# A change to a kernel

A Trainium2 kernel in raw Bass. Each change is traced through the code before it is run; then its result is given, and at the end why.

## The inputs

From the reference program:

~~~python
D_MODEL = 1024
BATCH = 1
SEQ = 128
DEPTH = 2
DEC_BATCH = 1
DEC_SEQ = 512
PAST_LEN = 128
GRID_W = 64
HEAD_DIM = 64
N_GROUPS = 4
GROUP_WIDTH = D_MODEL // N_GROUPS
N_HEADS = GROUP_WIDTH // HEAD_DIM
D_FF = ((8 * D_MODEL // 3 + 255) // 256) * 256
N_MOD = 9
GLA_RANK = 16
GLA_TAU = 16.0
CHUNK = 64
Q_BLOCK = 128
NA_KH = 8
NA_KW = 16
NA_QC = 16
NA_KCB = NA_QC + NA_KW
ROPE_BASE = 10000.0
EPS = 1e-6
SPLIT_SIZES = (GROUP_WIDTH,) * 4 + (2 * GLA_RANK,) + (GROUP_WIDTH,) * 3 + (GROUP_WIDTH,) * 4 + (2 * N_HEADS, 2 * N_HEADS) + (GROUP_WIDTH,) * 4
N_IN = sum(SPLIT_SIZES)
SPLIT_POINTS = tuple(int(s) for s in np.cumsum(SPLIT_SIZES)[:-1])
kernel_name = 'hybrid_diffusion_step'
~~~

The reference program's inputs, by name, type and shape:

~~~text
x_prompt: float32 [1, 128, 1024]
x_sample: float32 [1, 512, 1024]
cache_na_k: float32 [1, 2, 4, 128, 64]
cache_na_v: float32 [1, 2, 4, 128, 64]
state_gla: float32 [1, 2, 2, 4, 64, 64]
state_mlstm_C: float32 [1, 2, 2, 4, 64, 64]
state_mlstm_n: float32 [1, 2, 2, 4, 64]
state_mlstm_m: float32 [1, 2, 2, 4]
state_ret: float32 [1, 2, 2, 4, 64, 64]
c: float32 [1, 1024]
c_ctx: float32 [1024]
w_mod: float32 [2, 1024, 9216]
b_mod: float32 [2, 9216]
norm_w: float32 [2, 6, 1024]
ffn_w1: float32 [2, 2, 1024, 2816]
ffn_w3: float32 [2, 2, 1024, 2816]
ffn_w2: float32 [2, 2, 2816, 1024]
w_in: float32 [2, 1024, 3888]
w_out: float32 [2, 1024, 1024]
gla_w_a2: float32 [2, 2, 16, 256]
gla_b_a: float32 [2, 2, 256]
gla_norm_w: float32 [2, 64]
na_rpb: float32 [2, 4, 15, 31]
mlstm_b_i: float32 [2, 2, 4]
mlstm_b_f: float32 [2, 2, 4]
ret_decay: float32 [2, 2, 4]
ret_norm_w: float32 [2, 64]
~~~

## The kernel

This version passes the check below. Parts that the changes do not touch are left out, as marked.

~~~python
import concourse.bass as bass
from concourse import mybir
from contextlib import ExitStack
FP = mybir.dt.float32
FR = mybir.dt.float32r
ALU = mybir.AluOpType
ACT = mybir.ActivationFunctionType
AXX = mybir.AxisListType.X
P = 128
DM = 1024
KT = DM // P
SEQ, DEC = 128, 512
NTOK = SEQ + DEC
NT = NTOK // P
HALF = NTOK // 2
DEPTH = 2
FF = 2816
FT = FF // P
HD = 64
NH = 4
GW = NH * HD
EPS = 1e-6
BANK = 512
GF_T = FT // 2
SLOTS = 2
SLOT_W = 2 * DM
QSCALE = HD ** -0.5
TAU = 16.0
NEG = -1e30
ROWS, GRID_W, WIN = DEC // 64, 64, 16
SW = 2 * (HD + 1)
MOD_U = 3 * KT // 2
# ... lines 33 to 37 left out
U_D = U_A + 4
U_B = U_D + 4
# ... lines 40 to 62 left out
def build(nc, I, O):
    ctx = ExitStack()
    with ctx:
        def sb(name, words):
            return ctx.enter_context(nc.sbuf_tensor(name, [P, words], FP))
# ... lines 68 to 80 left out
        rstd = sb("rstd", NTOK)
        small = sb("small", 256)
        def split_sb(name, words):
            return ctx.enter_context(nc.sbuf_tensor(name, [P, 2, words], FR))
        h2 = split_sb("h2", KT * NTOK)[:, :, :].rearrange("p s (k n) -> p s k n", k=KT)
        w_split = [split_sb(f"wsplit{i}", SLOT_W) for i in range(SLOTS)]
        ARENA_W = 20736
        arena_at = -(-nc.sbuf_base // 32) * 32
        arena = sb("arena", ARENA_W)
        a2 = nc.alloc_sbuf_tensor_at("hidden", [P, 2, GF_T * NTOK], FR, offset=arena_at)[:, :, :]\
            .rearrange("p s (k n) -> p s k n", k=GF_T)
        ps = ctx.enter_context(nc.psum_tensor("ps", [P, 8 * BANK], FP))
# ... lines 93 to 95 left out
        def W(name, parts=P):
            a, w = PARAMS[name]
            return par[0:parts, a:a + w]
        def area(a, w):
            return arena[:, a:a + w]
        def tiles(ap, n):
            return ap.rearrange("p (t n) -> p t n", t=n)
        sqb = area(2 * GF_T * NTOK, NTOK)
        mrow = area(2 * GF_T * NTOK + NTOK, 256)
        yT = tiles(area(ARENA_W - KT * NTOK, KT * NTOK), KT)
        OT = tiles(area(0, 1280), NT)
        FM = tiles(area(1280, 2560), 4)
        TM0 = 3840
        T0 = TM0 + 5140
# ... lines 110 to 125 left out
        kTok = area(TM0 + 2580, 1280)
        ktC = area(TM0 + 3860, 1280)
        Wk = area(T0 + 3624, 1280)
        Bk = area(TM0 + 2560, 1280)
        QM = tiles(area(TM0, 1280), 2)
        KM = tiles(area(T0 + 4904, 1280), 2)
        wa2 = area(TM0 + 3840, 4 * P)
        Va = area(ARENA_W - 2560, 1280)
        Ga = area(TM0 + 1280, 1280)
        RQK = tiles(area(ARENA_W - 5120, 2560), NT)
        rot1 = tiles(area(TM0, 2560), NT)
        rot2 = tiles(area(T0, 2560), NT)
        Vd = area(TM0 + 2560, 1280)
        Gd = area(TM0 + 3840, 1280)
        ktD = area(T0 + 5160, 1280)
# ... lines 141 to 147 stand in the diff
        ident, ones = C("ident"), C("ones")
        causal = C("causal").rearrange("p (z i) -> p z i", z=2)
        anti = C("anti").rearrange("p (z i) -> p z i", z=2)
# ... lines 151 to 163 left out
        acc_add = sem("acc_add")
# ... lines 165 to 171 left out
        na_out = sem("na_out")
        m_out = sem("m_out")
        unit_done = sem("unit_done")
        unit_evac = sem("unit_evac")
        par_loaded = sem("par_loaded")
        mod_ready = sem("mod_ready")
        sq_ready = sem("sq_ready")
# ... lines 179 to 229 left out
        UD = lambda n: n + 1 + SLOTS
        EV = lambda n: n + 1 + 2
# ... lines 232 to 234 left out
        half = lambda n: (n % 2) * 4 * BANK
        G_C, G_A, G_D = 0, 1, 2
        CAT_TURNS = range(5, 11)
        R = lambda g, z, t: (g * 2 + z) * NT + t + 1
# ... lines 239 to 260 left out
        with nc.Fori(0, DEPTH) as l:
            with nc.Block() as block:
                @block.sync
                def _(sp):
                    sp.dma_start(par[:, :], I["par"][l]).then_inc(par_loaded, 16)
                    def load(n, words, src, i=0, du=2, ds=2):
                        if n - SLOTS in SPLIT:
                            sp.wait_ge(split_done, i * ds + SD(n - SLOTS))
                        else:
                            sp.wait_ge(unit_done, i * du + UD(n - SLOTS))
                        sp.dma_start(slot_ap(n, words), src).then_inc(loaded[slot(n)], 16)
# ... lines 272 to 306 left out
                def _(pool):
                    def split(n, words, i=0, du=2):
                        pool.wait_ge(loaded[slot(n)], i * (8 * du) + use(n))
                        k = SPLIT.index(n)
                        if k >= SLOTS:
                            pool.wait_ge(unit_done, i * du + UD(SPLIT[k - SLOTS]))
                        pool.sem_inc(split_begun, 1)
                        w, src = split_ap(n, words), slot_ap(n, words)
                        nc.gpsimd.tensor_scalar(w[:, 0], src, 1.0, 1.0, ALU.mult, ALU.mult).then_inc(pool_hi, 1)
# ... lines 316 to 339 left out
                def _(pe):
                    mm = pe.matmul
                    pe.sem_inc(unit_done, SLOTS)
                    def claim(n, i=0, du=2):
                        pe.wait_ge(split_done, i * 2 + SD(n))
                        pe.wait_ge(unit_evac, i * du + (n + 1))
                        return half(n)
                    def three_pass(out, w, x, first, last):
                        mm(out, w[0], x[0], start=first, stop=False)
                        mm(out, w[0], x[1], start=False, stop=False)
                        return mm(out, w[1], x[0], start=False, stop=last)
                    def mod(n, i=0, du=2):
                        pe.wait_ge(loaded[slot(n)], i * (8 * du) + use(n))
                        pe.wait_ge(unit_evac, i * du + (n + 1))
                        w = tiles(slot_ap(n, SLOT_W), KT)
                        for k in range(KT):
                            last = mm(ps[0:2, half(n):half(n) + 256], cond[:, k, :], w[:, k, :],
                                      start=k == 0, stop=k == KT - 1)
                        last.then_inc(unit_done, 1)
                    def mod_turn(n, q, i=0):
                        pe.wait_ge(mrow_ready, i + (q + 1))
                        pe.sem_inc(turn_begun, 1)
                        for m in range(2):
                            c = half(n) + BANK + 2 * m
                            last = pe.transpose(ps[:, c:c + 2], mrow[0:2, m * P:(m + 1) * P], ident[0:2, 0:2])
# ... lines 365 to 378 stand in the diff
                        last.then_inc(ss_done, 1)
                        if fill:
                            fill()
                        pe.wait_ge(rstd_ready, v + 1)
                    def feature_major(base, w, x, cols=P, between=None, need=None):
                        nk = w.shape[2]
                        for a in range(2):
                            for k in range(nk):
                                if need and a == 0:
                                    need(k)
                                last = three_pass(ps[0:cols, base + a * BANK:base + a * BANK + HALF],
                                                  (w[:, 0, k, :], w[:, 1, k, :]),
                                                  [x[:, p, k, a * HALF:(a + 1) * HALF] for p in range(2)],
# ... lines 392 to 395 left out
                    def first_products(s, base, blocks):
# ... lines 397 to 404 left out
                        last.then_inc(unit_done, 1)
# ... lines 406 to 408 left out
                    def up(n, i=0, du=2, between=None):
# ... lines 410 to 414 left out
                        feature_major(base + 2 * BANK, value, h2).then_inc(unit_done, 1)
                    def down(n, i=0, between=None, need=None):
                        base = claim(n, i)
                        w = split_ap(n, GF_T * P).rearrange("p s (f c) -> p s f c", f=GF_T)
                        feature_major(base, w, a2, between=between, need=need).then_inc(unit_done, 1)
# ... lines 420 to 456 left out
                    def features(n, need=None):
# ... lines 458 to 461 left out
                        last.then_inc(unit_done, 1)
                    def tokens(n):
# ... lines 464 to 470 left out
                        last.then_inc(unit_done, 1)
# ... lines 472 to 477 left out
                    def scan_group(g, z, k2, q2, qi, kt, v, vw):
# ... lines 479 to 486 left out
                        def scores(t):
# ... lines 488 to 496 left out
                            for f, a in HEADS:
                                rows = slice(a * HD, (a + 1) * HD)
# ... lines 499 to 553 left out
                    pe.wait_ge(unit_evac, EV(U_C + 3))
# ... lines 555 to 558 left out
                    pe.wait_ge(unit_evac, EV(U_A))
# ... lines 560 to 582 left out
                    pe.wait_ge(unit_evac, EV(U_A + 3))
                    pe.wait_ge(wa2_loaded, 16)
                    for z in range(2):
# ... lines 586 to 594 left out
                        pe.wait_ge(unit_evac, EV(U_D + z))
# ... lines 596 to 606 left out
                    pe.wait_ge(unit_evac, EV(U_D + 3))
# ... lines 608 to 615 left out
                    for z in range(2):
# ... lines 617 to 619 left out
                        scan_group(G_D, z, FM[:, 2:4, :], FM[:, 0:2, :], QD, tiles(ktD, NT), tiles(Vd, NT), HD)
                    pe.wait_ge(ot_done, R(G_D, 1, NT - 1))
                    features(U_B)
# ... lines 623 to 630 stand in the diff
                        t, h = b // NH, b % NH
                        f, a = HEADS[h]
                        if b >= 2:
# ... lines 634 to 645 stand in the diff
                        if b:
                            pe.wait_ge(na_ptc, b)
                        for j in range(1 if b < NH else NT):
                            last = tr(4 * BANK + j * P, SB[b % 2][:, j * P:(j + 1) * P])
                        last.then_inc(na_pt, 1)
                    def na_values(b):
# ... lines 652 to 656 left out
                        o = (6 + b % 2) * BANK
                        for j in range(n):
                            v = vb[:, 0, :] if t == 0 else vb[:, 1 + j, :] if j < NT - 1 else vc
# ... lines 660 to 667 stand in the diff
                            na_scores(b + 2)
                        na_values(b)
                    pe.wait_ge(na_oc, NT * NH)
# ... lines 671 to 681 left out
                def _(act):
# ... lines 683 to 686 left out
                    def norm(v, n0, per):
                        for k in range(KT):
                            if v % 2 == 0:
                                if v:
                                    act.wait_ge(x_ready, KT * (v // 2 - 1) + k + 1)
                                last = fn(yT[:, k, :], xT[:, k, :], ACT.Square)
# ... lines 693 to 699 stand in the diff
                                act.drain()
                                if k == 0:
                                    act.wait_ge(mod_ready, v // 2 + 1)
                                for c, cols in enumerate((slice(0, SEQ), slice(SEQ, NTOK))):
                                    last = fn(yT[:, k, cols], yT[:, k, cols], ACT.Copy,
                                              scale=gg_all[:, v // 2, k, c:c + 1])
# ... lines 706 to 708 left out
                        fn(halves(rstd[:, :]), acc(2 * BANK), ACT.Ln, scale=1.0 / DM, bias=eps)
                        act.drain()
                        fn(rstd[:, :], rstd[:, :], ACT.Exp, scale=-0.5).then_inc(rstd_ready, 1)
                    def modulate(s):
                        for k in range(KT):
                            act.wait_ge(hmul_ready, KT * s + k + 1)
                            for c, cols in enumerate((slice(0, SEQ), slice(SEQ, NTOK))):
                                last = fn(h2[:, 0, k, cols], yT[:, k, cols], ACT.Identity,
                                          bias=modS[:, 3 * KT * s + k, c:c + 1])
                            last.then_inc(h_hi, 1)
                    def ffn(s, j):
                        def one(n, i2, f, count, per):
                            act.wait_ge(a_lo, i2 * per + (count + 1))
                            act.wait_ge(unit_done, i2 * 2 + UD(n))
                            fn(halves(rstd[:, :]), acc(half(n)), ACT.Silu).then_inc(silu_done, 1)
                            act.wait_ge(unit_evac, i2 * 2 + EV(n))
# ... lines 725 to 731 stand in the diff
                            n = U_FFN[s] + grp * GRP_U[s]
                            c = j * FT + grp * GF_T
                            hi = a2[:, 0].rearrange("p k n -> p (k n)")
                            if s == 0:
                                with act.Fori(0, GF_T) as i:
                                    one(n + 1, i, hi[:, bass.ds(i * NTOK, NTOK)], c, 1)
                            else:
                                with act.Fori(0, GF_T // 2) as i:
                                    for u in range(2):
                                        one(n + u, i, hi[:, bass.ds(i * (2 * NTOK) + u * NTOK, NTOK)], c + u, 2)
                                one(n + GF_T - 1, 0, a2[:, 0, GF_T - 1, :], c + GF_T - 1, 0)
                    def three(dst, base):
                        for a in (0, 512, 1024):
                            w = min(512, 1280 - a)
                            last = fn(dst[:, a:a + w], ps[:, base + a:base + a + w], ACT.Copy)
                        return last
                    def softplus(buf, n):
                        act.drain()
                        fn(buf, buf, ACT.Exp, scale=-1.0)
                        act.drain()
                        return fn(buf, buf, ACT.Ln, bias=1.0)
                    def head_rstd(c):
# ... lines 754 to 756 left out
                        act.drain()
                        fn(small[:, 64:84], small[:, 64:84], ACT.Exp, scale=-0.5).then_inc(nrm_out, 1)
# ... lines 759 to 765 left out
                    def evac(n, dst, scale=1.0):
                        act.wait_ge(unit_done, UD(n))
                        act.wait_ge(unit_evac, EV(n - 1))
                        fn(dst, tiles(ps[:, half(n):half(n) + NT * GW], NT), ACT.Copy, scale=scale)\
                            .then_inc(unit_evac, 1)
                    def state_in(g, z):
# ... lines 772 to 774 left out
                        src = I["st_c"][l, z] if g == G_C else I["st_ad"][l, 0 if g == G_A else 1, z]
                        act.dma_start(Sin[:, order(z)[0], :, 0:w], src).then_inc(init_loaded, 16)
                    def state_out(g, z):
                        w = SW if g == G_C else P
                        act.wait_ge(t_done, R(g, z, 0))
                        act.dma_start((O["mc"], O["gla"], O["ret"])[g][l, z], Tst[:, 0, :, 0:w]).then_inc(st_out, 16)
# ... lines 781 to 795 left out
                    act.dma_start(O["mm"][l], small[0:64, 0:1]).then_inc(m_out, 16)
# ... lines 797 to 799 left out
                    fn(GM[0:64, :], GM[0:64, :], ACT.Exp, scale=-1.0).then_inc(gate_exp, 1)
# ... lines 801 to 804 left out
                    fn(small[:, 24:44], ps[:, 7 * BANK:7 * BANK + 20], ACT.Copy).then_inc(gate_cols, 1)
# ... lines 806 to 813 left out
                    act.wait_ge(unit_evac, EV(U_C + 3))
# ... lines 815 to 818 left out
                    for z in range(2):
# ... lines 820 to 828 left out
                        fn(small[:, 96:126], small[:, 96:126], ACT.Exp, scale=1.0 / TAU).then_inc(ae_ready, 1)
# ... lines 830 to 834 left out
                    act.wait_ge(unit_evac, EV(U_A + 3))
# ... lines 836 to 847 left out
                    for z in range(2):
                        for h, (f, a) in enumerate(HEADS):
                            fn(Dm[:, z, a, f, :], diff[:, z, :], ACT.Exp, scale=lg[:, 4 * z + h:4 * z + h + 1])
                        for f in range(2):
                            fn(qdec[:, z, f, :], prow[:, z, :], ACT.Exp, scale=lg[:, 8 + 2 * z + f:9 + 2 * z + f])
                    fn(small[:, 160:168], small[:, 160:168], ACT.Exp)
                    fn(small[:, 168:172], lg[:, 8:12], ACT.Exp, scale=float(P)).then_inc(dec_ready, 1)
                    for t in range(NT):
                        act.wait_ge(rt_done, t + 1)
                        b = (t % 2) * BANK
                        fn(FM[:, :, t * P:(t + 1) * P], tiles(ps[:, b:b + BANK], 4), ACT.Copy).then_inc(rt_evac, 1)
                    for z in range(2):
                        state_in(G_D, z)
                        state_out(G_D, z)
                    act.wait_ge(unit_evac, EV(U_D + 3))
                    head_rstd(2)
                    fn(Gd, Gd, ACT.Silu).then_inc(act_gate, 1)
# ... lines 865 to 871 stand in the diff
                        n = P if b < NH else NTOK
                        act.wait_ge(na_max, b + 1)
                        fn(SB[b % 2][:, 0:n], SB[b % 2][:, 0:n], ACT.Exp, bias=small[:, 176 + b:177 + b],
                           accum_out=small[:, 200 + b:201 + b]).then_inc(na_e, 1)
                    def turned(b):
                        n = P if b < NH else NTOK
# ... lines 878 to 880 left out
                        for a in range(0, n, BANK):
                            w = min(BANK, n - a)
                            last = fn(PT[:, a:a + w], ps[:, 4 * BANK + a:4 * BANK + a + w], ACT.Copy)
# ... lines 884 to 889 left out
                            probs(b + 2)
                        if b in CAT_TURNS:
                            cat_upper(b - CAT_TURNS[0])
# ... lines 893 to 898 stand in the diff
                    ffn(2, 1)
                    norm(5, U_ALL - KT, 1)
                @block.vector
                def _(dve):
                    V = nc.vector
                    dve.sem_inc(unit_evac, 2)
# ... lines 905 to 909 left out
                    bmod = W("bmod")
                    normw = tiles(W("normw"), 6)
                    def mod_rows(n, i2):
                        dve.wait_ge(unit_done, i2 * 2 + UD(n))
                        V.tensor_copy(mrow[0:2, :], ps[0:2, half(n):half(n) + 256]).then_inc(mrow_ready, 1)
                    def mod_cols(n, q, i1=0):
                        dve.wait_ge(mtr_done, i1 + (q + 1))
                        m = i1 * 2 + 2 * q
                        V.tensor_tensor(modS[:, bass.ds(m, 2), :], tiles(ps[:, half(n) + BANK:half(n) + BANK + 4], 2),
                                        par[:, bass.ds(m + PARAMS["bmod"][0], 2)]
                                        .unsqueeze(2).to_broadcast([P, 2, 2]), ALU.add).then_inc(unit_evac, 1)
                    def mod_scales(s):
                        m0 = 3 * KT * s
                        g = lambda i: normw[:, i, :].unsqueeze(2).to_broadcast([P, KT, 2])
                        V.scalar_tensor_tensor(gg_all[:, s], modS[:, m0 + 2 * KT:m0 + 3 * KT, :],
                                               1.0 if s == 1 else 0.5, g(2 * s + 1), ALU.mult, ALU.mult)
# ... lines 926 to 937 stand in the diff
                        dve.wait_ge(rstd_ready, 2 * s + 1)
                        parts = tuple(enumerate((slice(0, SEQ), slice(SEQ, NTOK))))
                        for k in range(KT + 1):
                            if k < KT:
                                for c, cols in parts:
                                    last = V.scalar_tensor_tensor(yT[:, k, cols], xT[:, k, cols],
                                                                  gs_all[:, s, k, c:c + 1], rstd[:, cols],
                                                                  ALU.mult, ALU.mult)
                                last.then_inc(hmul_ready, 1)
                            if k:
                                m = k - 1
                                dve.wait_ge(h_hi, KT * s + m + 1)
                                for c, cols in parts:
                                    last = V.scalar_tensor_tensor(h2[:, 1, m, cols], yT[:, m, cols],
# ... lines 952 to 954 left out
                    def norm_out(s):
                        dve.wait_ge(rstd_ready, 2 * s + 2)
                        for k in range(KT + 1):
                            if k < KT:
                                dve.wait_ge(y_scaled, KT * s + k + 1)
                                V.tensor_tensor(yT[:, k, :], yT[:, k, :], rstd[:, :], ALU.mult).then_inc(y_norm, 1)
# ... lines 961 to 964 left out
                    def ffn(s, j):
                        lo, hi = (a2[:, p].rearrange("p k n -> p (k n)") for p in (1, 0))
                        def one(n, i2, at, count, per):
                            dve.wait_ge(silu_done, i2 * per + (count + 1))
                            V.tensor_tensor(halves(rstd[:, :]), halves(rstd[:, :]), acc(half(n) + 2 * BANK), ALU.mult)\
                                .then_inc(unit_evac, 1)
# ... lines 971 to 973 left out
                        def down(n, i2, dst, grp):
                            dve.wait_ge(unit_done, i2 * 2 + UD(n))
# ... lines 976 to 980 left out
                            last.then_inc(unit_evac, 1)
                        y0 = ARENA_W - KT * NTOK
                        for grp in range(2):
# ... lines 984 to 986 left out
                            if s == 0:
                                mod_rows(n, 0)
                                with dve.Fori(0, GF_T) as i:
                                    mod_cols(n, q, i)
                                    one(n + 1, i, bass.ds(i * NTOK, NTOK), c, 1)
                                    mod_rows(n + 2, i)
                                mod_cols(n + 2 * GF_T, q + GF_T)
                                n += GF_T + MOD_U
                            else:
                                with dve.Fori(0, GF_T // 2) as i:
                                    for u in range(2):
                                        one(n + u, i, bass.ds(i * (2 * NTOK) + u * NTOK, NTOK), c + u, 2)
                                one(n + GF_T - 1, 0, slice((GF_T - 1) * NTOK, GF_T * NTOK), c + GF_T - 1, 0)
                                n += GF_T
# ... lines 1001 to 1014 stand in the diff
                        dst = dst.rearrange("p k n -> p (k n)").rearrange("p (a n) -> p a n", a=4)
                        if scale is None:
                            last = V.tensor_copy(dst, src)
                        else:
                            last = V.tensor_scalar(dst, src, scale, None, ALU.mult)
                        last.then_inc(unit_evac, 1)
                    def evac_tokens(n, dst, scale=1.0):
                        dve.wait_ge(unit_done, UD(n))
                        src = ps[:, half(n):half(n) + NT * GW]
                        if len(dst.shape) == 4:
                            src = src.rearrange("p (t h e) -> p t h e", t=NT, h=NH)
                        else:
                            src = tiles(src, NT)
                        V.tensor_scalar(dst, src, scale, None, ALU.mult).then_inc(unit_evac, 1)
                    def scan_group(g, z, bmask, decay):
                        def attention(t):
# ... lines 1031 to 1053 left out
                            V.tensor_tensor(Asb[t % 2], pr, m, ALU.mult).then_inc(a_done, 1)
                        def output(t):
                            dve.wait_ge(o_done, R(g, z, t))
                            o = (6 + t % 2) * BANK
                            if g == G_C:
# ... lines 1059 to 1061 left out
                                else:
# ... lines 1063 to 1066 left out
                                    dve.drain()
                                    V.tensor_tensor(CT[:, t], CT[:, t], out, ALU.add).then_inc(ot_done, 1)
                            elif z == 0:
                                V.tensor_copy(OT[:, t, :], ps[:, o:o + GW]).then_inc(ot_done, 1)
# ... lines 1071 to 1091 left out
                        for a, b in zip(o[:-1], o[1:]):
                            dve.drain()
# ... lines 1094 to 1098 left out
                        if g == G_A:
                            dve.drain()
# ... lines 1101 to 1111 left out
                    def cat_lower(k):
                        dve.wait_ge(cat_hi, k + 1)
                        V.tensor_tensor(h2[:, 1, k, :], catP[k // 2][:, k % 2, :], h2[:, 0, k, :].bitcast(FP),
                                        ALU.subtract).then_inc(cat_split, 1)
                    def head_norm(c, w, gate, centred):
                        heads = [P, NT * NH, HD]
                        sq = Tq
                        dve.drain()
                        if centred:
                            V.reduce_sum(small[:, 64:84], OTh, axis=AXX)
                            dve.drain()
                            V.tensor_scalar(small[:, 64:84], small[:, 64:84], 1.0 / HD, None, ALU.mult)
                            dve.drain()
                            V.tensor_tensor(OTh, OTh, small[:, 64:84].unsqueeze(2).to_broadcast(heads), ALU.subtract)
                            dve.drain()
                        dve.wait_ge(st_out, 16 * 2 * (c + 1))
                        V.tensor_tensor(sq, OTh, OTh, ALU.mult)
                        dve.drain()
                        V.reduce_sum(small[:, 64:84], sq, axis=AXX).then_inc(nrm_in, 1)
                        dve.wait_ge(nrm_out, c)
                        V.tensor_tensor(OTh, OTh, small[:, 64:84].unsqueeze(2).to_broadcast(heads), ALU.mult)
                        dve.drain()
                        V.tensor_tensor(OTh, OTh, w.unsqueeze(1).to_broadcast(heads), ALU.mult)
                        dve.drain()
                        dve.wait_ge(act_gate, c + 1)
                        V.tensor_tensor(OTh, OTh, gate.rearrange("p (a e) -> p a e", e=HD), ALU.mult)\
# ... lines 1138 to 1147 stand in the diff
                    dve.drain()
                    mod_scales(0)
                    norm_in(0)
                    ffn(0, 0)
                    dve.drain()
# ... lines 1153 to 1156 left out
                    dve.wait_ge(unit_done, UD(U_GATES))
                    b0 = half(U_GATES)
                    gb = W("gb")
# ... lines 1160 to 1163 left out
                    V.tensor_scalar(halves(GY[0:64, :]), acc(b0 + 2 * BANK)[0:64], gb[0:64, 1:2], None, ALU.add)\
                        .then_inc(unit_evac, 1)
                    dve.drain()
# ... lines 1167 to 1174 left out
                    dve.drain()
                    V.tensor_tensor(GY[0:64, :], GY[0:64, :], GK[0:64, :], ALU.subtract)
                    dve.drain()
# ... lines 1178 to 1187 left out
                    dve.drain()
# ... lines 1189 to 1198 left out
                    dve.drain()
                    V.tensor_copy(rlast[r0], GY[r0, P - 1::P])
                    V.tensor_copy(small[32:36, 10:10 + NT], GY[r1, 0::P])
                    dve.drain()
# ... lines 1203 to 1206 left out
                    V.tensor_tensor(wprev, rlast, mprev, ALU.add).then_inc(gate_log, 1)
                    dve.wait_ge(gate_cols, 1)
                    for z in range(2):
                        if z:
                            dve.wait_ge(u_done, R(G_C, 0, NT - 1))
                        V.tensor_tensor(ktC.rearrange("p (t h e) -> p t h e", t=NT, h=NH),
                                        kTok.rearrange("p (t h e) -> p t h e", t=NT, h=NH),
                                        GT[:, :, 3, z * 32:z * 32 + NH].unsqueeze(3).to_broadcast([P, NT, NH, HD]),
                                        ALU.mult).then_inc(kt_ready, 1)
                        scan_group(G_C, z, C("blockn"),
                                   lambda f, t: small[:, 24 + (2 * z + f) * NT + t:25 + (2 * z + f) * NT + t])
                        dve.drain()
# ... lines 1219 to 1222 left out
                        dve.drain()
                        V.tensor_tensor(dt, dt, GT[:, :, 2, z * 32:z * 32 + NH], ALU.max)
                        dve.drain()
                        V.reciprocal(d, d)
                        dve.drain()
# ... lines 1228 to 1231 left out
                        else:
                            V.tensor_tensor(num, num, inv, ALU.mult)
                            dve.drain()
                            V.tensor_tensor(o4, o4, num, ALU.add)
                        dve.drain()
                    dve.wait_ge(act_gate, 1)
                    V.tensor_tensor(OT, OT, tiles(Oc, NT), ALU.mult).then_inc(fin_ready, 1)
# ... lines 1239 to 1241 left out
                    for z in range(2):
                        dve.wait_ge(asp_done, z + 1)
                        V.scalar_tensor_tensor(Wk, QM.rearrange("p f n -> p (f n)"), 0.0, Wk, ALU.min, ALU.subtract)
                        dve.drain()
# ... lines 1246 to 1249 left out
                        dve.drain()
# ... lines 1251 to 1259 left out
                        V.tensor_tensor(KM, KM, FM[:, 2:4, :], ALU.mult).then_inc(aqk_ready, 1)
# ... lines 1261 to 1264 left out
                    dve.drain()
# ... lines 1266 to 1276 left out
                    dve.drain()
                    V.tensor_tensor(RQK, rot1, rot2, ALU.add).then_inc(rot_ready, 1)
# ... lines 1279 to 1281 left out
                    dve.drain()
                    V.tensor_tensor(lg, lg, small[:, 144:156], ALU.subtract)
                    dve.drain()
# ... lines 1285 to 1293 left out
                    V.tensor_tensor(dm, dm, causal.unsqueeze(2).to_broadcast([P, 2, 4, P]), ALU.mult)
                    dve.wait_ge(rt_evac, NT)
                    for z in range(2):
                        if z:
                            dve.wait_ge(o_done, R(G_D, 0, NT - 1))
                        V.tensor_tensor(ktD.rearrange("p (t h e) -> p t h e", t=NT, h=NH),
                                        RQK[:, :, GW:2 * GW].rearrange("p t (h e) -> p t h e", h=NH),
                                        small[:, 160 + 4 * z:164 + 4 * z].unsqueeze(1).unsqueeze(3)
                                        .to_broadcast([P, NT, NH, HD]), ALU.mult)
                        V.tensor_tensor(QD.rearrange("p f (t i) -> p f t i", t=NT),
                                        FM[:, 0:2, :].rearrange("p f (t i) -> p f t i", t=NT),
                                        qdec[:, z].unsqueeze(2).to_broadcast([P, 2, NT, P]), ALU.mult)\
# ... lines 1306 to 1317 stand in the diff
                        c = (h % 2) * 2 * BANK
                        s = SB[b % 2]
                        dve.wait_ge(na_s, b + 1)
                        if b >= 2:
                            dve.wait_ge(na_pt, b - 1)
                        if t == 0:
                            V.tensor_copy(s[:, 0:P], ps[:, c:c + P]).then_inc(na_read, 1)
                            n = P
                        else:
                            m = (h * 14 + 6 - 2 * (t - 1)) * HD
                            V.tensor_tensor(s[:, 0:DEC], ps[:, c:c + DEC], rpb[:, m:m + DEC], ALU.add)
                            V.tensor_copy(s[:, DEC:NTOK], ps[:, c + BANK:c + BANK + P]).then_inc(na_read, 1)
                            n = NTOK
                        dve.drain()
                        V.tensor_reduce(out=small[:, 176 + b:177 + b], in_=s[:, 0:n], op=ALU.max, axis=AXX,
                                        negate=True).then_inc(na_max, 1)
                    def na_outp(b):
# ... lines 1335 to 1337 left out
                        dve.drain()
                        o = (6 + b % 2) * BANK
                        last = V.tensor_scalar(OT[:, t, h * HD:(h + 1) * HD], ps[:, o:o + HD],
                                               small[:, 220 + b:221 + b], None, ALU.mult)
# ... lines 1342 to 1350 left out
                    dve.drain()
                    dve.sem_inc(fin_ready, 1)
                    cat_lower(6)
                    cat_lower(7)
# ... lines 1355 to 1363 stand in the diff
                    norm_out(2)
            nums = sorted(s.num for s in sems)
            assert nums == list(range(nums[0], nums[-1] + 1))
            nc.sync.sem_clear(range(nums[0], nums[-1] + 1))
            nc.all_engine_barrier()
        with nc.Block() as block:
            @block.sync
            def _(sp):
                sp.dma_start(O["y"], xT).then_inc(y_out, 16)
                sp.wait_ge(y_out, 16)
def constants():
# ... lines 1375 to 1390 left out
    lo = np.clip(q - WIN // 2, 0, GRID_W - WIN)
# ... lines 1392 to 1403 left out
def lay_out(v):
# ... lines 1405 to 1454 left out
    for h in range(NH):
        fa, a = h // 2, h % 2
        rows, cols = slice(a * HD, (a + 1) * HD), slice(a * HD, (a + 1) * HD)
# ... lines 1458 to 1467 left out
OUTS = {"y": (P, KT, NTOK), "nak": (DEPTH, P, 2, P), "nav": (DEPTH, P, GW), "gla": (DEPTH, 2, P, 2, P),
        "ret": (DEPTH, 2, P, 2, P), "mc": (DEPTH, 2, P, 2, SW), "mm": (DEPTH, 64, 1)}
def kernel(**inputs):
# ... lines 1471 to 1475 left out
    I = {k: nc.dram_tensor("in_" + k, a.shape, FP, kind="ExternalInput").ap() for k, a in arrays.items()}
    O = {k: nc.dram_tensor("out_" + k, s, FP, kind="ExternalOutput").ap() for k, s in OUTS.items()}
# ... lines 1478 to 1481 left out
    nak = o["nak"].reshape(DEPTH, 2, HD, 2, P).transpose(0, 3, 1, 4, 2).reshape(1, DEPTH, NH, P, HD)
# ... lines 1483 to 1486 left out
    mm = np.stack([o["mm"][:, 0:NH, 0], o["mm"][:, 32:32 + NH, 0]], 1)[None]
# ... lines 1488 to 1491 left out
~~~

## The check

Each version is built for the chip and then run in the instruction-level simulator with its race detector on. The run must end, and the outputs must be finite and agree with the reference within bounds. A version can fail by a data race, a semaphore race, a deadlock, NaN or inf, wrong values, a read of memory that it has not written, or a refusal by the build. The simulator fills memory that was never written with NaN and refuses most reads of bytes that still belong to an earlier tile.

## Change 1, to the kernel above

~~~diff
--- before.py
+++ after.py
@@ -141,7 +141,12 @@
         QD = tiles(area(TM0, 1280), 2)
         Dm = area(T0 + 3624, 1024).rearrange("p (z a f i) -> p z a f i", z=2, a=2, f=2)
         qdec = area(T0 + 4648, 512).rearrange("p (z f i) -> p z f i", z=2, f=2)
-        Vn = area(TM0, 1280)
+        qk2 = nc.alloc_sbuf_tensor_at("na_qk", [P, 2, 4 * NTOK], FR, offset=arena_at + 4 * 1280)[:, :, :]\
+            .rearrange("p s (f n) -> p s f n", f=4)
+        kc2 = nc.alloc_sbuf_tensor_at("na_kc", [P, 2, 2 * P], FR, offset=arena_at + 4 * 6400)[:, :, :]\
+            .rearrange("p s (f n) -> p s f n", f=2)
+        knew = tiles(area(6912, 2 * P), 2)
+        Vn = area(T0 + 5504, 1280)
         SB = [area(T0 + NTOK * i, NTOK) for i in (0, 1)]
         PT = area(T0 + 1280, NTOK)
         rpb = area(T0 + 1920, NH * 14 * HD)
@@ -365,14 +370,14 @@
                         last.then_inc(mtr_done, 1)
                     def sums(v, n, fill=None):
                         pe.wait_ge(unit_evac, EV(n - 1))
-                        if v % 2 == 0:
+                        if v and v % 2 == 0:
                             for k in range(KT):
                                 pe.wait_ge(sq_ready, KT * v + k + 1)
                                 for a in range(2):
                                     last = mm(ps[:, (2 + a) * BANK:(2 + a) * BANK + HALF], ones, yT[:, k, a * HALF:(a + 1) * HALF],
                                               start=k == 0, stop=k == KT - 1)
                         else:
-                            pe.wait_ge(acc_add, KT * (v // 2 + 1))
+                            pe.wait_ge(acc_add, KT * ((v + 1) // 2 + 1))
                             for a in range(2):
                                 last = mm(ps[:, (2 + a) * BANK:(2 + a) * BANK + HALF], ones, rstd[:, a * HALF:(a + 1) * HALF],
                                           start=True, stop=True)
@@ -623,8 +628,6 @@
                     concat(3)
                     features(U_B + 1)
                     tokens(U_B + 2)
-                    pe.wait_ge(unit_evac, EV(U_B + 2))
-                    kc = tiles(W("kc"), 2)
                     vc = W("vc")
                     vb = tiles(Vn, NT)
                     def na_scores(b):
@@ -634,12 +637,14 @@
                             pe.wait_ge(na_read, b - 1)
                         rows = slice(a * HD, (a + 1) * HD)
                         c = a * 2 * BANK
-                        q = FM[rows, f, t * P:(t + 1) * P]
+                        q = [qk2[rows, p, f, t * P:(t + 1) * P] for p in range(2)]
+                        def keys(c, k):
+                            return three_pass(ps[:, c:c + k[0].shape[-1]], q, k, True, True)
                         if t == 0:
-                            last = mm(ps[:, c:c + P], q, FM[rows, 2 + f, 0:P], start=True, stop=True)
+                            last = keys(c, [qk2[rows, p, 2 + f, 0:P] for p in range(2)])
                         else:
-                            mm(ps[:, c:c + DEC], q, FM[rows, 2 + f, P:NTOK], start=True, stop=True)
-                            last = mm(ps[:, c + BANK:c + BANK + P], q, kc[rows, f, :], start=True, stop=True)
+                            keys(c, [qk2[rows, p, 2 + f, P:NTOK] for p in range(2)])
+                            last = keys(c + BANK, [kc2[rows, p, f, :] for p in range(2)])
                         last.then_inc(na_s, 1)
                     def na_turn(b):
                         pe.wait_ge(na_e, b + 1)
@@ -660,8 +665,10 @@
                             last = mm(ps[:, o:o + HD], PT[:, j * P:(j + 1) * P], v[:, h * HD:(h + 1) * HD],
                                       start=j == 0, stop=j == n - 1)
                         last.then_inc(na_o, 1)
+                    pe.wait_ge(unit_evac, EV(U_B + 1))
                     na_scores(0)
                     na_scores(1)
+                    pe.wait_ge(unit_evac, EV(U_B + 2))
                     for b in range(NT * NH):
                         na_turn(b)
                         if b + 2 < NT * NH:
@@ -693,7 +700,7 @@
                             else:
                                 act.wait_ge(unit_evac, EV(n0 + k // per))
                                 if k:
-                                    act.wait_ge(acc_add, KT * (v // 2) + k)
+                                    act.wait_ge(acc_add, KT * (v // 2 + 1) + k)
                                 last = fn(sqb, yT[:, k, :], ACT.Square)
                             last.then_inc(sq_ready, 1)
                             if v % 2:
@@ -725,7 +732,6 @@
                             fn(f, rstd[:, :], ACT.Copy).then_inc(a_hi, 1)
                         act.preload_act_table_set("silu_and_others")
                         if s:
-                            act.wait_ge(na_out, 32)
                             act.wait_ge(st_out, 6 * 16)
                             act.wait_ge(m_out, 16)
                         for grp in range(2):
@@ -865,7 +871,7 @@
                     concat(3)
                     act.dma_start(rpb, I["rpb"][l]).then_inc(rpb_loaded, 16)
                     act.wait_ge(unit_evac, EV(U_B + 2))
-                    act.dma_start(O["nak"][l], FM[:, 2:4, 0:P]).then_inc(na_out, 16)
+                    act.dma_start(O["nak"][l], knew).then_inc(na_out, 16)
                     act.dma_start(O["nav"][l], Vn[:, 0:GW]).then_inc(na_out, 16)
                     ln_exp()
                     def probs(b):
@@ -893,6 +899,7 @@
                     concat(4, 4 * BANK)
                     cat_upper(6)
                     cat_upper(7)
+                    act.wait_ge(na_out, 32)
                     norm(3, U_OUT, 2)
                     norm(4, 0, 1)
                     modulate(2)
@@ -926,12 +933,13 @@
                         V.scalar_tensor_tensor(gs_all[:, s], modS[:, m0 + KT:m0 + 2 * KT, :], 1.0, g(2 * s),
                                                ALU.add, ALU.mult).then_inc(mod_ready, 1)
                     def add_square(v, k, i=0):
-                        dve.wait_ge(sq_ready, i * 2 + (KT * (2 * v + 1) + k + 1))
+                        dve.wait_ge(sq_ready, i * 2 + (KT * v + k + 1))
+                        sq = sqb if v else yT[:, k, :]
                         if k == 0:
-                            last = V.tensor_copy(rstd[:, :], sqb)
+                            last = V.tensor_copy(rstd[:, :], sq)
                         else:
-                            dve.wait_ge(acc_add, i * 2 + (KT * v + k))
-                            last = V.tensor_tensor(rstd[:, :], rstd[:, :], sqb, ALU.add)
+                            dve.wait_ge(acc_add, i * 2 + (KT * ((v + 1) // 2) + k))
+                            last = V.tensor_tensor(rstd[:, :], rstd[:, :], sq, ALU.add)
                         last.then_inc(acc_add, 1)
                     def norm_in(s):
                         dve.wait_ge(mod_ready, s + 1)
@@ -1001,14 +1009,14 @@
                             for u in range(2):
                                 down(n + u, 0, yT[:, u, :], grp)
                             if grp:
-                                add_square(s, 0)
+                                add_square(2 * s + 1, 0)
                             with dve.Fori(0, KT // 2 - 1) as i:
                                 for u in range(2):
                                     down(n + 2 + u, i, arena[:, bass.ds(i * (2 * NTOK) + (y0 + (2 + u) * NTOK), NTOK)],
                                          grp)
                                     if grp:
-                                        add_square(s, 1 + u, i)
-                        add_square(s, KT - 1)
+                                        add_square(2 * s + 1, 1 + u, i)
+                        add_square(2 * s + 1, KT - 1)
                     def evac_features(n, dst, scale=None):
                         dve.wait_ge(unit_done, UD(n))
                         src = ps[:, half(n):half(n) + 4 * BANK].rearrange("p (a n) -> p a n", a=4)[:, :, 0:HALF]
@@ -1138,10 +1146,14 @@
                             .then_inc(fin_ready, 1)
                     Tq = area(T0, 1280).rearrange("p (a e) -> p a e", e=HD)
                     mod_rows(0, 0)
-                    with dve.Fori(0, MOD_U // 2 - 1) as i:
-                        for u in range(2):
-                            mod_cols(u, u, i * 2)
-                            mod_rows(1 + u, i)
+                    for a, b in ((0, 2), (2, MOD_U // 2 - 1)):
+                        with dve.Fori(0, b - a) as i:
+                            for u in range(2):
+                                mod_cols(2 * a + u, 2 * a + u, i * 2)
+                                mod_rows(2 * a + 1 + u, i)
+                        if a == 0:
+                            for k in range(KT):
+                                add_square(0, k)
                     mod_cols(MOD_U - 2, MOD_U - 2)
                     mod_rows(MOD_U - 1, 0)
                     mod_cols(MOD_U - 1, MOD_U - 1)
@@ -1306,12 +1318,26 @@
                             .then_inc(kt_ready, 1)
                         scan_group(G_D, z, C("block"), lambda f, t: small[:, 168 + 2 * z + f:169 + 2 * z + f])
                     head_norm(2, W("rnw"), Gd, True)
-                    evac_features(U_B, FM[:, 0:2, :], QSCALE)
-                    evac_features(U_B + 1, FM[:, 2:4, :])
-                    evac_tokens(U_B + 2, tiles(Vn, NT))
+                    kc = tiles(W("kc"), 2)
+                    V.tensor_copy(kc2[:, 0], kc)
+                    def evac_split(n, f, scale):
+                        dve.wait_ge(unit_done, UD(n))
+                        src = ps[:, half(n):half(n) + 4 * BANK].rearrange("p (a n) -> p a n", a=4)[:, :, 0:HALF]
+                        hi, lo = (qk2[:, p, f:f + 2, :].rearrange("p k n -> p (k n)")
+                                  .rearrange("p (a n) -> p a n", a=4) for p in range(2))
+                        V.tensor_scalar(hi, src, scale, None, ALU.mult)
+                        if f:
+                            V.tensor_copy(knew, src[:, 0::2, 0:P])
+                        dve.drain()
+                        V.scalar_tensor_tensor(lo, src, scale, hi.bitcast(FP), ALU.mult, ALU.subtract)\
+                            .then_inc(unit_evac, 1)
+                    evac_split(U_B, 0, QSCALE)
+                    V.tensor_tensor(kc2[:, 1], kc, kc2[:, 0].bitcast(FP), ALU.subtract)
                     dve.wait_ge(rpb_loaded, 16)
                     r3 = rpb.rearrange("p (m c) -> p m c", c=HD)
                     V.tensor_tensor(r3, r3, C("namask").unsqueeze(1).to_broadcast([P, 14 * NH, HD]), ALU.add)
+                    evac_split(U_B + 1, 2, 1.0)
+                    evac_tokens(U_B + 2, tiles(Vn, NT))
                     dve.drain()
                     def na_in(b):
                         t, h = b // NH, b % NH
@@ -1355,9 +1381,9 @@
                     for q in range(4):
                         evac_features(U_OUT + q, yT[:, 2 * q:2 * q + 2, :])
                         for k in range(max(0, 2 * q - 2), 2 * q):
-                            add_square(1, k)
+                            add_square(3, k)
                     for k in (KT - 2, KT - 1):
-                        add_square(1, k)
+                        add_square(3, k)
                     norm_out(1)
                     norm_in(2)
                     ffn(2, 1)
~~~

### Trace

1. The diff, in order:
- Arena views: new `qk2`, `kc2`, `knew`; `Vn` moves.
- `sums`: norm 0 now uses `rstd` and `acc_add`.
- PE neighbourhood attention: scores become `three_pass` over split operands, and start after `EV(U_B + 1)`.
- `norm`: odd norms get a new `acc_add` threshold.
- ACT: the `na_out` wait moves from `ffn` to just before `norm(3)`; the key output reads `knew`.
- `mod_scales` neighbour: `add_square` is re-indexed by norm and reads `yT` for norm 0.
- `ffn` and U_OUT callers pass 1, 3, 5.
- The DVE modulation loop is cut in two, with eight squares between.
- DVE group B: `evac_split`, the `kc2` writes, and reordered rpb work.

2. Arena words. TM0 = 3840 and T0 = 8980. `qk2` has 2·4·640 = 5120 words, 1280..6400: high half 1280..3840, low half 3840..6400. `kc2` is 6400..6912 and `knew` 6912..7168. SB is 8980..10260, PT 10260..10900, rpb 3584 words to 14484. `Vn` is 14484..15764. These are disjoint. `Vn` crosses sqb (14080..14720), mrow (14720..14976), ktD (14140..15420) and yT (15616 on). Byte offsets 5120 and 25600 from `arena_at` are multiples of 32, so alignment of fp32r holds.

3. Does a new write hit data still being read? `evac_split(U_B, ...)` first waits `unit_done` at UD(U_B). PE issues `features(U_B)` after the D scan, and matmuls complete in program order, so FM and QD readers are finished. `V.tensor_copy(kc2[:, 0], kc)` has no such wait and lands in Vd (6400..7680). It follows `scan_group(G_D, 1)`, whose `output(t)` waits `o_done` through t = 4. PE's exact order inside the scan is left out. However, the printed `dve.wait_ge(o_done, R(G_D, 0, NT - 1))` already protects ktD, the state update operand, so the last o_done follows the update matmul in that queue. Vd is free.

4. `kc2` contents: high is written, `evac_split(U_B)` drains, then `V.tensor_tensor(kc2[:, 1], kc, kc2[:, 0].bitcast(FP), ...)`. The next `evac_split` drains before its increment, so PE's wait on `EV(U_B + 1)` covers both halves. `qk2` low query values are older still. The key low half carries the increment itself.

5. Shapes: src is [P,4,320], and `qk2[:, p, f:f+2, :]` flattens to 1280 and splits as [P,4,320]. `src[:, 0::2, 0:P]` picks chunks 0 and 2, tokens 0..127 of each feature tile: [P,2,128], matching `knew` and O["nak"][l]. The subtraction has one PSUM and one SBUF input, which the Trainium skill permits. Scores write N = 128, 512, 128, each within one bank; head rows begin at 0 or 64. Each `three_pass` closes its own group before another starts in that bank.

6. Can `na_scores(0)` or `(1)` strike the unevacuated U_B + 2? Scores use banks 0..3. The unit constants are partly left out. The printed DVE counting gives 12 modulation units, then two FFN groups of 11 + 12 + 8 = 31, reaching 74. One gate unit and four units each for C, A and D would make U_B = 87; this is inference about the unseen constants. It agrees with gate columns in bank 7 while the gate unit is in half 0. Then U_B + 1 = 88 uses banks 0..3 and is evacuated by the awaited count; U_B + 2 = 89 uses banks 4..6. `na_turn` writes bank 4 only after `EV(U_B + 2)`. No bank is shared.

7. Does the new rpb order deadlock? DVE evacuates U_B, then waits `rpb_loaded` before evacuating U_B + 1. ACT issues that DMA after `concat(3)`, and PE places `concat(3)` before `features(U_B + 1)`. Nothing printed in that chain needs EV(U_B + 1). The rpb addition is followed by drains before `na_in`.

8. `Vn` and outputs. The nav DMA reads 14484..14740, and `norm(3)` writes sqb up to 14720. The new `act.wait_ge(na_out, 32)` stands before `norm(3)`, so both DMAs have landed. `knew` meets `hidden` only in ffn(2), later on the same ACT queue; DVE's low write follows ACT's high write. The `Vn` tail meets yT words 15616..15764, written by U_OUT evacuation. DVE waits for that unit, which PE issues after every `na_values`. The placement of `catP` is left out, so its disjointness from `Vn` and `qk2` cannot be computed here.

9. `acc_add` counts: norms 0, 1, 3, 5 contribute 8 each, to 8, 16, 24, 32. `sums` waits KT·((v+1)//2+1) = 8, 16, 24, 32. `add_square` waits 0 + k, 8 + k, 16 + k, 24 + k. ACT odd norms wait 8 + k, 16 + k, 24 + k before reusing sqb. In the loop for v = 1, trip 0 has k = 1, 2; trip 2 adds 4, giving k = 5, 6; k = 7 follows. `sq_ready` at v = 5 begins at 41, matching forty squares from norms 0..4. The even norms 2 and 4 retain their PE path.

10. Norm 0 data: ACT squares xT into yT[k] and increments. DVE waits k + 1, copies k = 0 to `rstd`, and adds the others after each previous acc_add. PE waits 8 and reads `rstd`; ACT rewrites `rstd` only after ss_done. The old per-k wait in PE is replaced, and yT is overwritten by DVE itself in norm_in after its reads. The layer boundary has an all-engine barrier.

11. Split modulation loop: first range trips 0,1 serve columns 0..3 and rows 1..4. Second range trips 0,1,2 serve `mod_cols(4 + u, 4 + u, 2i)`: thresholds 5,6 through 9,10 and m = 8,10 through 16,18. Rows are 5..10, with unit_done offsets equal to the former ones. The tail handles 10 and 11. Every parity is kept. DVE waiting for eight squares does not block ACT, whose norm-0 square loop has no DVE wait.

12. Weighing: no certain failure appears. The riskiest new access is the early score write into PSUM, closed by `pe.wait_ge(unit_evac, EV(U_B + 1))` with the parity of step 6. Next is the nav source under sqb, closed by the moved `na_out` wait. The remaining uncertainty is the unseen `catP` area and unit constants. The forecast is that the version passes.

Verdict before the run: it passes the check (chance of passing: 83 in 100).

### Result

The version passed the check.

## Why change 1 passed

A near version failed with a data race:

~~~text
RaceCondition: Single-core race (core 0)
WRITE(arena) without proper synchronization with prior op READ(arena) that updates na_out to 32, but this WRITE only waited on na_out >= 0. The prior op is SDMA packets on HWDGE queue of Activation (qActDynamicHW) engines 0,1,2,3,4,5,6,7,8,9,10,11,12,13,14,15 (#17 on engine 0).
[cut]
~~~

From that version to this one:

~~~diff
--- before.py
+++ after.py
@@ -733,5 +733,4 @@
                         act.preload_act_table_set("silu_and_others")
                         if s:
-                            act.wait_ge(na_out, 32)
                             act.wait_ge(st_out, 6 * 16)
                             act.wait_ge(m_out, 16)
@@ -901,4 +900,5 @@
                     cat_upper(6)
                     cat_upper(7)
+                    act.wait_ge(na_out, 32)
                     norm(3, U_OUT, 2)
                     norm(4, 0, 1)
~~~

The likeliest place to break is the new address of `Vn`. `area(T0 + 5504, 1280)` starts at word 8980 + 5504 = 14484, and the value output reads `Vn[:, 0:GW]`, words 14484..14740. `sqb` holds 14080..14720, so the two share 236 words. `norm(3)` fills it with `fn(sqb, yT[:, k, :], ACT.Square)` on the same queue that issued the DMA. Issuing a DMA does not finish its reads, and the waits printed in that branch concern `unit_evac` and `acc_add`.

`act.wait_ge(na_out, 32)` before `norm(3)` closes this. Two DMAs add 16 each, so 32 is the full count of both. The Trainium skill's DMA page says only the full increment shows that a transfer has landed.

The near version had this wait only inside `ffn`, which ACT reaches after `norm(3)`. Its message reports an arena write that waited on `na_out >= 0` against the read that raises `na_out` to 32, the second DMA, from `Vn`. The writer is not named; the first `sqb` square is the likely one. The deciding rule, that an engine's write over bytes a DMA on an HWDGE queue reads needs a wait that shows that DMA complete, comes from the message. Moving that one line removed the race. The old wait in `ffn` is then redundant, since `ffn(2, 1)` comes later on the same queue.

The trace in hindsight. The forecast was right. Step 8 decided it: it found the nav read at 14484..14740 under `sqb` up to 14720 and closed it with the moved wait. Step 12 ranked this second, behind the early score writes; the near run shows it was a race that really appears. Step 3 inferred the scan's matmul order, step 6 the unit numbers, step 8 the order of the low `hidden` write, and step 10 the `ss_done` wait, all from left-out lines; step 8 left the place of `catP` open. The pass settles these doubts for the simulator only; a chip was not run.

To carry over. When a buffer that an output DMA reads is moved in a shared arena, compute the new range of the words that the DMA reads against every scratch view, and check that the full completion wait stands before the first write to any of those words, not merely before the next large phase.
